# A change to a kernel

A Trainium2 kernel in Tile. Each change is traced through the code before it is run; then its result is given, and at the end why.

## The inputs

From the reference program:

~~~python
D_MODEL = 2048
BATCH = 1
SEQ = 512
DEPTH = 1
D_MIX = D_MODEL
D_SGU = D_MIX // 2
D_NA = D_MIX - D_SGU
SGU_CHUNK = 128
SGU_GROUP = 128
SGU_GROUPS = D_SGU // SGU_GROUP
NA_HEAD_DIM = 64
NA_HEADS = D_NA // NA_HEAD_DIM
GRID_W = 64
NA_KH_MAX = 8
NA_KW = 16
NA_QC = 16
NA_KC = NA_QC + NA_KW
IN_SPLITS = (D_SGU, 2 * D_SGU, 3 * D_SGU, 3 * D_SGU + D_NA, 3 * D_SGU + 2 * D_NA, 3 * D_SGU + 3 * D_NA)
D_IN = 3 * D_SGU + 4 * D_NA
DEEPNORM_ALPHA = (2 * DEPTH) ** 0.25
DEEPNORM_BETA = (8 * DEPTH) ** -0.25
ADA_SCALE = 0.1
LN_EPS = 1e-5
kernel_name = "hybrid_sgu_natten_deepnorm_adaln"
_first_inputs = setup_inputs
_narrow_inputs = setup_inputs
_drawn_inputs = setup_inputs
def setup_inputs(seed: int = 0) -> dict:
    key = jax.random.key(seed)
    ks = jax.random.split(key, 14)
    f32 = jnp.float32
    n = lambda k, s: jax.random.normal(k, s, f32)
    return {
        "x": n(ks[0], (BATCH, SEQ, D_MODEL)),
        "c": n(ks[1], (BATCH, D_MODEL)),
        "w_ada": n(ks[2], (DEPTH, D_MODEL, 3 * D_MODEL)) * (D_MODEL ** -0.5) * ADA_SCALE,
        "b_ada": n(ks[3], (DEPTH, 3 * D_MODEL)) * 0.01,
        "w_in": n(ks[4], (DEPTH, D_MODEL, D_IN)) * (D_MODEL ** -0.5),
        "sgu_norm_g": 1.0 + 0.02 * n(ks[5], (DEPTH, D_SGU)),
        "sgu_norm_b": 0.02 * n(ks[6], (DEPTH, D_SGU)),
        "w_spatial": n(ks[7], (DEPTH, SGU_GROUPS, SGU_CHUNK, SGU_CHUNK)) * (SGU_CHUNK ** -0.5),
        "b_spatial": 1.0 + 0.02 * n(ks[8], (DEPTH, SGU_GROUPS, SGU_CHUNK)),
        "rpb": 0.1 * n(ks[9], (DEPTH, NA_HEADS, 2 * NA_KH_MAX - 1, 2 * NA_KW - 1)),
        "w_out": n(ks[10], (DEPTH, D_MIX, D_MODEL)) * (D_MIX ** -0.5) * DEEPNORM_BETA,
        "ln_g": 1.0 + 0.02 * n(ks[11], (DEPTH, D_MODEL)),
        "ln_b": 0.02 * n(ks[12], (DEPTH, D_MODEL)),
    }
def setup_inputs(seed=0):
    import zlib
    import numpy as np
    out = dict(_first_inputs(seed))
    spreads = {}
    factors = {'b_ada': 8.0,
     'sgu_norm_g': 8.0,
     'sgu_norm_b': 8.0,
     'b_spatial': 8.0,
     'rpb': 8.0,
     'ln_g': 2.905,
     'ln_b': 2.906}
    for name, (base, spread) in spreads.items():
        noise = np.random.default_rng([zlib.crc32(name.encode()), seed]).standard_normal(out[name].shape)
        drawn = base * np.exp(spread * noise) if base else spread * noise
        out[name] = __import__('jax').numpy.asarray(drawn.astype(out[name].dtype))
    for name, factor in factors.items():
        out[name] = (out[name] * factor).astype(out[name].dtype)
    return out
def setup_inputs(seed=0):
    out = dict(_narrow_inputs(seed))
    wider = {'sgu_norm_g': 5.23,
     'sgu_norm_b': 5.03,
     'b_spatial': 5.85,
     'rpb': 4.42,
     'ln_g': 3.27,
     'ln_b': 3.27}
    for name, times in wider.items():
        mean = out[name].mean()
        out[name] = (mean + times * (out[name] - mean)).astype(out[name].dtype)
    return out
def setup_inputs(seed=0):
    import zlib
    import numpy as np
    out = dict(_drawn_inputs(seed))
    spreads = {}
    factors = {}
    for name, (base, spread) in spreads.items():
        noise = np.random.default_rng([zlib.crc32(name.encode()), seed]).standard_normal(out[name].shape)
        drawn = base * np.exp(spread * noise) if base else spread * noise
        out[name] = __import__('jax').numpy.asarray(drawn.astype(out[name].dtype))
    for name, factor in factors.items():
        out[name] = (out[name] * factor).astype(out[name].dtype)
    return out
~~~

## The kernel

This version passes the check below. Parts that the changes do not touch are left out, as marked.

~~~python
from contextlib import ExitStack
import concourse.bass as bass
import concourse.tile as tile
from concourse import mybir
from concourse.masks import make_identity
from concourse._compat import with_exitstack
F32 = mybir.dt.float32
F32R = mybir.dt.float32r
AF = mybir.ActivationFunctionType
ALU = mybir.AluOpType
AX = mybir.AxisListType
PSUM = bass.MemoryType.PSUM
P = 128
D = 2048
T = 512
NK = D // P
NT = T // P
ALPHA = 2.0 ** 0.25
EPS = 1e-5
DH = 64
RPB_LEN = 512
COL_U, COL_V, COL_ZA = 0, 1024, 2048
COL_Q, COL_K, COL_VB, COL_ZB = 3072, 4096, 5120, 6144
RAW = 4
RAWG = 2
ADA = 6
SETS = 3
V, U, ZA, VZ0, KQ0 = range(5)
SEGMENTS = [([0], [VZ0, V, U, ZA, KQ0]), ([1], [VZ0, V, U, ZA, KQ0]), ([2], [VZ0, V, U, ZA, KQ0]), ([3], [VZ0, V, U, ZA, KQ0]),
            ([4, 5], [VZ0, V, U, ZA, KQ0]), ([6, 7], [KQ0, V, U, VZ0, ZA])]
BEFORE_LAST = 5 * 6
AHEAD, PER_PAIR = 16, 16
LASTS = [0, 0, 1, 1, 1, 1, 1, 0, 1, 0]
PACE_FIRST = (1.5, 18)
PACES = [(1.2, 2.95), (1.2, 3.15), (1.2, 3.3), (1.2, 3.15)]
PACE_GATE = (1.6, 2)
SPLIT = [1280, 1280, 1280, 1536]
QUERIES = [(0, 192), (64, 320), (192, 448), (320, 512)]
SLOTS = [0, 192, 448, 704, 896]
def run(main, side, pace=1, start=0):
    for i, _ in enumerate(main):
        if i >= start:
            for _ in range(int((i - start + 1) / pace) - int((i - start) / pace)):
                next(side, None)
    for _ in side:
        pass
@with_exitstack
def hybrid_kernel(ctx: ExitStack, tc: tile.TileContext, x, c, w_ada, b_ada_cols, b_gate, w_in,
                  sgu_g, sgu_b, w_sp, b_sp, rpb, band_mask, w_out, ln_g, ln_b, out):
    nc = tc.nc
    pin = tc.keep_in_program_order
    const = ctx.enter_context(tc.tile_pool(name="const", bufs=1))
    wst = ctx.enter_context(tc.tile_pool(name="wst", bufs=3))
    ps_m = ctx.enter_context(tc.tile_pool(name="ps_m", bufs=4, space=PSUM))
    ps_x = ExitStack()
    ps_a = ps_x.enter_context(tc.tile_pool(name="ps_a", bufs=1, space=PSUM))
    rings = {"x": [ps_x.enter_context(tc.tile_pool(name="ps_x", bufs=2, space=PSUM))], "m": [ps_m]}
    turn = [0]
    def bank(ring="x"):
        turn[0] += ring == "m"
        pool = rings[ring][turn[0] % 5 == 0 if len(rings[ring]) > 1 else 0]
        return pool.tile([P, T], F32, name="ps" + ring, tag=ring)
    x_v = x.rearrange("(n p) d -> n p d", p=P)
# ... lines 64 to 67 left out
    c_sb = const.tile([P, NK], F32, name="c_sb")
    nc.sync.dma_start(out=c_sb, in_=c)
    bada = const.tile([P, 2, NK], F32, name="bada")
    nc.scalar.dma_start(out=bada, in_=b_ada_cols.rearrange("p (s k) -> p s k", s=2))
    nc.vector.tensor_scalar(out=bada[:, 1, :], in0=bada[:, 1, :], scalar1=1.0, scalar2=None, op0=ALU.add)
    one = const.tile([P, 1], F32, name="one")
    nc.vector.memset(one, 1.0)
    mask = const.tile([P, 160], F32, name="mask")
    nc.scalar.dma_start(out=mask, in_=band_mask)
    nc.scalar.activation(out=c_sb, in_=c_sb, func=AF.Silu)
    ident = const.tile([P, P], F32, name="ident")
    make_identity(nc, ident)
    mhalf = const.tile([P, 16], F32, name="mhalf")
    nc.vector.memset(mhalf, -0.5)
    h_hi = const.tile([P, NK, T], F32R, name="h_hi")
    h_lo = const.tile([P, NK, T], F32R, name="h_lo")
    gate1 = const.tile([P, D], F32, name="gate1")
    def tok(t):
        return slice(t * P, (t + 1) * P)
    def rsqrt_var(var, n, rstd):
        t = wst.tile([P, n], F32, name="vareps", tag="vareps", bufs=2)
        nc.vector.tensor_scalar(out=t, in0=var, scalar1=EPS, scalar2=None, op0=ALU.add)
        nc.gpsimd.tensor_tensor(out=rstd, in0=t, in1=mhalf[:, :n], op=ALU.pow)
    plan = []
    loaded = []
    ready = []
    at = [0, 0]
# ... lines 95 to 97 left out
    def plan_group(src, pieces, ks, lo):
        for k0 in ks:
            plan.append((src, k0, pieces, lo))
    def gate_part(step):
        return step // 2, slice((step % 2) * 1024, (step % 2 + 1) * 1024)
    def pump():
        while True:
            gate = at[0] < len(plan) and isinstance(plan[at[0]], int)
            room = (RAWG if gate else RAW) - sum(g == gate for g, _ in loaded)
            w_room = at[0] < len(plan) and room > 0
            a_room = bool(ada_before) and len(ada_tiles) < ADA
            if a_room and (ada_before[0] <= at[0] or not w_room):
                ada_load[0](ada_tiles)
                ada_before.pop(0)
            elif w_room and (not ada_before or ada_before[0] > at[0]):
                load_w()
            else:
                return
    def load_w():
        what = plan[at[0]]
        at[0] += 1
        if isinstance(what, int):
            j, cs = gate_part(what)
            raw = hold[0].tile([P, 1024], F32, name="rawg", tag="rawg", bufs=RAWG)
            nc.sync.dma_start(out=raw, in_=w_ada_v[:, j, 2 * D + cs.start:2 * D + cs.stop])
        else:
            src, k0, pieces, _ = what
            raw = wst.tile([P, 1024], F32, name="raw", tag="raw", bufs=RAW)
            o = 0
            for c0, w in pieces:
                nc.sync.dma_start(out=raw[:, o:o + 2 * w].rearrange("p (k w) -> p k w", k=2), in_=src[:, k0:k0 + 2, c0:c0 + w])
                o += 2 * w
        loaded.append((isinstance(what, int), raw))
    def split_w():
        pump()
        if not loaded:
            load_w()
        what = plan[at[1]]
        at[1] += 1
        raw = loaded.pop(0)[1]
        if isinstance(what, int):
            j, cs = gate_part(what)
            nc.vector.scalar_tensor_tensor(out=gate1[:, cs], in0=raw, scalar=c_sb[:, j:j + 1], in1=gate1[:, cs],
                                           op0=ALU.mult, op1=ALU.add)
            return
        _, k0, pieces, lo = what
        shape = [P, 1024]
        if len(plan) - 6 < at[1] <= len(plan) - 2:
            hi = hold[0].tile(shape, F32R, name="khi", tag="khi", bufs=4)
            low = hold[0].tile(shape, F32R, name="klo", tag="klo", bufs=4)
        else:
            if at[1] <= BEFORE_LAST and at[1] % (SETS + 1) == 0:
                hi, low = [hold[0].tile(shape, F32R, name=n, tag="extra", bufs=2) for n in ("xhi", "xlo")]
            else:
                hi = wst.tile(shape, F32R, name="whi", tag="whi", bufs=SETS)
                low = wst.tile(shape, F32R, name="wlo", tag="wlo", bufs=SETS)
        nc.scalar.copy(out=hi, in_=raw)
        eng = nc.gpsimd if lo == "pool" else nc.vector
        eng.tensor_tensor(out=low, in0=raw, in1=hi.bitcast(F32), op=ALU.subtract)
        ready.append((hi, low, k0, [w for _, w in pieces]))
    def next_ws(n):
        while at[1] < len(plan) and len(ready) < depth[0] + (at[1] < BEFORE_LAST):
            split_w()
        return [ready.pop(0) for _ in range(n)]
    def next_w():
        return next_ws(1)[0]
    def mm3(ps, wl, i, kl, chan_major, first, last, part=slice(0, T), of=lambda i: slice(i, T, 4)):
        hi, lo, k0, widths = wl
        kk = k0 + kl
        col, o = i * P if chan_major else part.start, 0
        for w in widths:
            if col < w:
                break
            col, o = col - w, o + 2 * w
        cs = slice(o + kl * w + col, o + kl * w + (col + P if chan_major else part.stop))
        if chan_major:
            trip = ((hi[:, cs], h_hi[:, kk, :]), (hi[:, cs], h_lo[:, kk, :]), (lo[:, cs], h_hi[:, kk, :]))
        else:
            t_hi, t_lo = h_hi[:, kk, of(i)], h_lo[:, kk, of(i)]
            trip = ((t_hi, hi[:, cs]), (t_hi, lo[:, cs]), (t_lo, hi[:, cs]))
        for j, (a, b) in enumerate(trip):
            nc.tensor.matmul(ps, lhsT=a, rhs=b, start=first and j == 0, stop=last and j == 2)
    def mm_vz(ps, wl, i, kl, first, last):
        if i >= 2:
            mm3(ps, wl, i, kl, True, first, last)
            return
        hi, lo, k0, (w, _) = wl
        cs = slice(kl * w, (kl + 1) * w)
        for t in range(2):
            a_hi, a_lo = [h[:, k0 + kl, tok(2 * i + t)] for h in (h_hi, h_lo)]
            for j, (a, b) in enumerate(((a_hi, hi), (a_hi, lo), (a_lo, hi))):
                nc.tensor.matmul(ps[:, t * w:(t + 1) * w], lhsT=a, rhs=b[:, cs], start=first and t == 0 and j == 0,
                                 stop=last and t == 1 and j == 2)
    def project(kind, evac):
        pss = [bank("m") for _ in range(4)]
        for ch in range(8):
            wl = next_w()
            for i in range(4):
                for kl in range(2):
                    ends = ch + kl == 0, ch == 7 and kl == 1
                    if kind == "vz":
                        mm_vz(pss[i], wl, i, kl, *ends)
                    else:
                        mm3(pss[i], wl, i, kl, kind == "c", *ends)
                if ch == 7:
                    evac(i, pss[i])
                yield
    KQS = [[(COL_K + q * 256, 256), (COL_Q + q * 256, 256)] for q in range(4)]
    VZS = [[(COL_VB + q * 256, 256), (COL_ZB + q * 256, 256)] for q in range(4)]
    EVEN = list(range(0, NK, 2))
    firsts = {V: [(COL_V, 512)], U: [(COL_U, 512)], ZA: [(COL_ZA, 512)], VZ0: VZS[0], KQ0: KQS[0]}
    for pairs, order in SEGMENTS:
        for q in order:
            plan_group(w_in_v, firsts[q], [2 * pair for pair in pairs], "pool")
    for q in range(1, 4):
        for pieces in (VZS[q], KQS[q]):
            for k in EVEN:
                plan_group(w_in_v, pieces, [k], "pool" if k == 12 else "dve")
    first_gate = len(plan) - 48
    for step in range(32):
        plan.insert(first_gate + (step // 2) * 5 + 3 * (step % 2), step)
    for col in (COL_V, COL_U, COL_ZA):
        plan_group(w_in_v, [(col + 512, 512)], EVEN, "dve")
    for cg in range(4):
        plan_group(w_out_v, [(cg * 512, 512)], [8, 10, 12, 14, 0, 2, 4, 6], "dve")
    ya = ctx.enter_context(tc.tile_pool(name="ya", bufs=1))
    y_a0 = ya.tile([P, 4, T], F32, name="y_a0")
    y_a0 = [y_a0[:, i, :] for i in range(4)]
    res = []
    def vz_products(wl, last, evac=None):
        for i in range(4):
            for kl in range(2):
                mm_vz(res[i], wl, i, kl, False, last and kl == 1)
            if last:
                evac(i, res[i])
            yield
    mid = ExitStack()
    spool = mid.enter_context(tc.tile_pool(name="spool", bufs=1))
    def room(i, dtype=F32):
        return spool.tile([P, 1024], dtype, name="s", tag=f"s{i}")
    def four(*rooms):
        return [t[:, i * T:(i + 1) * T] for t in map(room, rooms) for i in range(2)]
    acc_v = four(0, 1)
    acc_z = four(2, 3)
    yb = mid.enter_context(tc.tile_pool(name="yb", bufs=1))
    y_b = [[t[:, i, :] for i in range(4)] for t in [yb.tile([P, 4, T], F32, name=f"y_b{i}") for i in range(2)]]
    accs = {V: (acc_v, False), U: (y_a0, True), ZA: (acc_z, True), KQ0: (y_b[1], True)}
    with tc.tile_pool(name="ph1", bufs=1) as ph1:
        hold[0] = ph1
        ada_groups = [(0, 1), (1, 1)] + [(k, 2) for k in EVEN[1:]]
        ada_plan = [(k0, nk, j0, 4 // nk) for k0, nk in ada_groups for j0 in range(0, NK, 4 // nk)]
        ada_at = [0]
        def load_ada(tiles):
            k0, nk, j0, step = ada_plan[ada_at[0]]
            ada_at[0] += 1
            w = nk * P
            wt = ph1.tile([P, step, 2, w], F32, name="wada", tag="ada", bufs=ADA)
            for s in range(2):
                nc.sync.dma_start(out=wt[:, :, s, :],
                                  in_=w_ada_v[:, j0:j0 + step, s * D + k0 * P:s * D + k0 * P + w])
            tiles.append(wt)
        ada_load[0] = load_ada
        for k0, nk in ada_groups:
            ada_before += [2 if k0 == 1 else 5 * k0 // 2] * (4 * nk)
        def ada_next():
            if not ada_tiles:
                pump()
            return ada_tiles.pop(0)
        modc = ph1.tile([P, 2, NK], F32, name="modc")
        xt = ph1.tile([P, NT, D], F32, name="xt")
        scratch = [gate1[:, i * T:(i + 1) * T] for i in range(4)]
        acc_ps = [ps_a.tile([P, T], F32, name=f"ada{i}") for i in range(2)]
        def ada_dve(k0, nk):
            w = nk * P
            step = 4 // nk
            part = [t[:, :2 * w].rearrange("p (s w) -> p s w", s=2) for t in acc_ps]
            for j0 in range(0, NK, step):
                wt = ada_next()
                for j in range(j0, j0 + step):
                    cj = c_sb[:, j:j + 1]
                    acc = part[j % 2]
                    if j < 2:
                        nc.vector.tensor_scalar(out=acc, in0=wt[:, j - j0], scalar1=cj, scalar2=None, op0=ALU.mult)
                    else:
                        nc.vector.scalar_tensor_tensor(out=acc, in0=wt[:, j - j0], scalar=cj, in1=acc, op0=ALU.mult, op1=ALU.add)
                pump()
                yield
            even, both = [scratch[i][:, :2 * w].rearrange("p (s w) -> p s w", s=2) for i in range(2)]
            nc.scalar.copy(out=even, in_=part[0])
            nc.vector.tensor_tensor(out=both, in0=part[1], in1=even, op=ALU.add)
            pc = acc_ps[0][:, T - 2:] if nk == 1 else bank()[:, :2 * nk]
            pc = pc.rearrange("p (s k) -> p s k", s=2)
            for s in range(2):
                for i in range(nk):
                    nc.tensor.matmul(pc[:, s, i:i + 1], lhsT=both[:, s, i * P:(i + 1) * P], rhs=one, start=True, stop=True)
            nc.vector.tensor_tensor(out=modc[:, :, k0:k0 + nk], in0=pc, in1=bada[:, :, k0:k0 + nk], op=ALU.add)
            yield
        def make_h(kk, direct=False):
            xn = xt[:, :, kk * P:(kk + 1) * P]
            h_hi_k, h_lo_k = [h[:, kk, :].rearrange("p (n k) -> p n k", n=NT) for h in (h_hi, h_lo)]
            sc, bi = modc[:, 1, kk:kk + 1], modc[:, 0, kk:kk + 1]
            if direct:
                nc.scalar.activation(out=h_hi_k, in_=xn, func=AF.Identity, scale=sc, bias=bi)
                pin(nc.vector.tensor_scalar(out=xn, in0=xn, scalar1=sc, scalar2=bi, op0=ALU.mult, op1=ALU.add))
            else:
                nc.scalar.activation(out=xn, in_=xn, func=AF.Identity, scale=sc, bias=bi)
                nc.scalar.copy(out=h_hi_k, in_=xn)
            nc.vector.tensor_tensor(out=h_lo_k, in0=xn, in1=h_hi_k.bitcast(F32), op=ALU.subtract)
        def prepare():
            for k0, nk in ada_groups:
                yield from ada_dve(k0, nk)
                for kk in range(k0, k0 + nk):
                    make_h(kk, k0 < 2)
                    yield
        prep = prepare()
        def advance(n):
            for _ in range(n):
                next(prep, None)
        mv = ph1.tile([P, NT, 2], F32, name="mv")
        rstd = ph1.tile([P, NT], F32, name="rstd")
        for n in range(NT):
            for i in range(0, D, 1024):
                nc.sync.dma_start(out=xt[:, n, i:i + 1024], in_=x_v[n][:, i:i + 1024])
        def first_norm(n):
            xn = xt[:, n, :]
            st = ph1.tile([P, 4, 6], F32, name="st", tag="st", bufs=2)
            for i in range(4):
                nc.vector.bn_stats(out=st[:, i, :], in_=xn[:, i * 512:(i + 1) * 512])
            nc.vector.bn_aggr(out=mv[:, n, :], in_=st)
            nc.gpsimd.tensor_scalar(out=mv[:, n, 0:1], in0=mv[:, n, 0:1], scalar1=-1.0, scalar2=0.0, op0=ALU.mult, op1=ALU.add)
            nc.gpsimd.tensor_scalar(out=rstd[:, n:n + 1], in0=mv[:, n, 1:2], scalar1=1.0, scalar2=EPS, op0=ALU.mult, op1=ALU.add)
            nc.gpsimd.tensor_tensor(out=rstd[:, n:n + 1], in0=rstd[:, n:n + 1], in1=mhalf[:, 0:1], op=ALU.pow)
            for q in range(4):
                cs = slice(q * T, (q + 1) * T)
                nc.gpsimd.tensor_scalar(out=xn[:, cs], in0=xn[:, cs], scalar1=mv[:, n, 0:1], scalar2=rstd[:, n:n + 1],
                                        op0=ALU.add, op1=ALU.mult)
                pt = bank("m").rearrange("p (i k) -> p i k", i=4)
                for i in range(4):
                    nc.tensor.transpose(pt[:, i, :], xn[:, q * T + i * P:q * T + (i + 1) * P], ident)
                nc.scalar.copy(out=xn[:, cs].rearrange("p (i k) -> p i k", i=4), in_=pt)
                yield
        for n in range(NT - 1):
            for _ in first_norm(n):
                pass
        lasts = first_norm(NT - 1)
        for what in LASTS:
            next(prep if what else lasts, None)
        res += [bank("m") for _ in range(4)]
        turn[0] = 4
        def sum_evac(q, i, ps, first):
            acc = accs[q][0][i]
            if first:
                nc.scalar.copy(out=acc, in_=ps)
            elif q in (ZA, KQ0):
                part = scratch[2 + i % 2]
                nc.scalar.copy(out=part, in_=ps)
                nc.gpsimd.tensor_tensor(out=acc, in0=part, in1=acc, op=ALU.add)
            else:
                nc.vector.tensor_tensor(out=acc, in0=ps, in1=acc, op=ALU.add)
        def sums(q, wls, i, first):
            ps = bank()
            for n, wl in enumerate(wls):
                for kl in range(2):
                    mm3(ps, wl, i, kl, accs[q][1], n + kl == 0, n == len(wls) - 1 and kl == 1)
                if n < len(wls) - 1:
                    yield
            sum_evac(q, i, ps, first)
            yield
        def first_segment():
            wz, wv = next_ws(2)
            for i in range(4):
                mm_vz(res[i], wz, i, 0, True, False)
            two = [bank() for _ in range(2)]
            for i in range(2):
                mm3(two[i], wv, i, 0, False, True, False)
            advance(6)
            for i in range(4):
                mm_vz(res[i], wz, i, 1, False, False)
            yield
            for i in range(2):
                mm3(two[i], wv, i, 1, False, False, True)
                sum_evac(V, i, two[i], True)
                yield
            for i in range(2, 4):
                yield from sums(V, [wv], i, True)
            for q in SEGMENTS[0][1][2:]:
                wls = next_ws(1)
                for i in range(4):
                    yield from sums(q, wls, i, True)
        def segment(s):
            pairs, order = SEGMENTS[s]
            for q in order:
                if q == VZ0:
                    for _ in pairs:
                        yield from vz_products(next_w(), False)
                else:
                    wls = next_ws(len(pairs))
                    for i in range(4):
                        yield from sums(q, wls, i, False)
        steps, taken, total = 0, 0, 11 * (len(EVEN) - 1)
        for s in range(len(SEGMENTS) - 1):
            for _ in (segment(s) if s else first_segment()):
                steps += 1
                at_least = steps * 11 / AHEAD if steps <= AHEAD else 11 + (steps - AHEAD) * 11 / PER_PAIR
                while taken < min(total, int(at_least)):
                    advance(1)
                    taken += 1
        advance(total)
    ps_x.close()
    ps_x = ExitStack()
    rings["x"][0] = ps_x.enter_context(tc.tile_pool(name="ps_x1", bufs=4, space=PSUM))
    nc.gpsimd.memset(gate1, 0.0)
    nc.scalar.dma_start(out=gate1[0:1, :], in_=b_gate)
    def sgu(half, v, y, gB, bB, wsT, bs, sv):
        hs = slice(half * 512, (half + 1) * 512)
        wsT, bs, sv = [t.rearrange("p (g q) -> p g q", g=4) for t in (wsT, bs, sv)]
        nc.scalar.dma_start(out=gB, in_=sgu_g[:, hs].to_broadcast([P, 512]))
        nc.scalar.dma_start(out=bB, in_=sgu_b[:, hs].to_broadcast([P, 512]))
        nc.scalar.dma_start(out=wsT, in_=w_sp[:, half * 4:(half + 1) * 4, :])
        nc.scalar.dma_start(out=bs, in_=b_sp[:, hs].rearrange("o (g p) -> o g p", g=4).to_broadcast([P, 4, P]))
        for n in range(4):
            mvs = wst.tile([P, 4, 2], F32, name="mvs", tag="mvs", bufs=2)
            rs = wst.tile([P, 4], F32, name="rss", tag="rss", bufs=2)
            st = wst.tile([P, 4, 6], F32, name="sts", tag="sts", bufs=2)
            for g in range(4):
                nc.vector.bn_stats(out=st[:, g, :], in_=v[n][:, tok(g)])
                nc.vector.bn_aggr(out=mvs[:, g, :], in_=st[:, g, :])
            rsqrt_var(mvs[:, :, 1], 4, rs)
            yield
            for g in range(4):
                nc.vector.tensor_scalar(out=v[n][:, tok(g)], in0=v[n][:, tok(g)], scalar1=mvs[:, g, 0:1],
                                        scalar2=rs[:, g:g + 1], op0=ALU.subtract, op1=ALU.mult)
            nc.gpsimd.tensor_tensor(out=v[n], in0=v[n], in1=gB, op=ALU.mult)
            nc.gpsimd.tensor_tensor(out=v[n], in0=v[n], in1=bB, op=ALU.add)
            yield
        yield
        for g in range(4):
            ps = bank()
            for n in range(4):
                nc.tensor.matmul(ps[:, tok(n)], lhsT=v[n][:, tok(g)], rhs=wsT[:, g, :], start=True, stop=True)
            nc.vector.tensor_tensor(out=sv, in0=ps.rearrange("p (n q) -> p n q", n=4),
                                    in1=bs[:, g:g + 1, :].to_broadcast([P, 4, P]), op=ALU.add)
            yg = y[g].rearrange("p (q n) -> p n q", n=4)
            nc.vector.tensor_tensor(out=yg, in0=sv, in1=yg, op=ALU.mult)
            yield
    att_ctx = ExitStack()
    att = att_ctx.enter_context(tc.tile_pool(name="att", bufs=2))
    hold[0] = att
    def evac_kq(kq):
        k2, klo, q2 = kq
        half = [slice(0, 64), slice(64, 128)]
        def f(i, ps):
            pr = i % 2
            for hd in range(2):
                own, other = half[hd], half[1 - hd]
                if i < 2:
                    t = k2[:, 2 * pr + hd, :]
                    nc.scalar.copy(out=t[own], in_=ps[own])
                    nc.scalar.copy(out=t[other], in_=ps[own])
                    nc.vector.tensor_tensor(out=klo[own, 2 * pr + hd, :], in0=ps[own], in1=t[own].bitcast(F32), op=ALU.subtract)
                else:
                    t = q2[:, 2 * pr + hd, :]
                    nc.scalar.copy(out=t[own], in_=ps[own])
                    nc.vector.tensor_tensor(out=t[other], in0=ps[own], in1=t[own].bitcast(F32), op=ALU.subtract)
        return f
    def y_slot(qi, pr):
        return y_b[qi // 2][(qi % 2) * 2 + pr]
    def evac_vz(qi, vb):
        def f(i, ps):
            if i >= 2:
                nc.scalar.activation(out=y_slot(qi, i - 2), in_=ps, func=AF.Silu)
            else:
                nc.scalar.copy(out=vb[:, 2 * i:2 * i + 2, :], in_=ps.rearrange("p (t c) -> p t c", t=2))
        return f
    v_hi = att.tile([P, 4, 4, P], F32R, name="v_hi", bufs=1)
    v_lo = att.tile([P, 4, 4, 64], F32R, name="v_lo", bufs=1)
    nc.vector.memset(v_hi[:, :, :, 64:].bitcast(F32), 1.0)
    klo = att.tile([P, 4, T], F32R, name="klo", bufs=1)
    for hd in range(2):
        nc.gpsimd.memset(klo[64 - 64 * hd:128 - 64 * hd, hd::2, :].bitcast(F32), 0.0)
    def attention(qi, kq, vb):
        k2, klo, q2 = kq
        def scores(pr, hd, s, top):
            h = 2 * pr + hd
            tt = att.tile([P, 256], F32, name="tt", tag="tt")
            nc.scalar.dma_start(out=tt, in_=rpb[qi * 4 + h])
            bm = att.tile([P, 640], F32, name="bm", tag="bm", bufs=2)
# ... lines 485 to 504 left out
        def ends(a):
            n = a.shape[-1] // 64
            return a.rearrange("p (i k) -> p i k", k=64)[:, 0:n:n - 1]
        def maxima(top, out):
            nc.vector.transpose(out, top)
            r = att.tile([P, 32], F32, name="r", tag="rr", bufs=1)
            nc.vector.tensor_reduce(out=r, in_=out.rearrange("p (b k) -> p b k", k=32), axis=AX.X, op=ALU.max)
            yield
            g = att.tile([32, 4, 32], F32, name="g", tag="g", bufs=1)
            for q in range(4):
                nc.vector.tensor_copy(out=g[:, q], in_=r[32 * q:32 * q + 32])
            m = att.tile([P, 32], F32, name="m", tag="m", bufs=1)
# ... lines 517 to 524 left out
        def shift(s, m):
            twice = s[:, 64:832].rearrange("p (i b k) -> p i b k", i=3, b=2)
            mid = m[:, 64:448].rearrange("p (i o k) -> p i o k", i=3, o=1).to_broadcast([P, 3, 2, P])
            nc.gpsimd.tensor_tensor(out=twice, in0=twice, in1=mid, op=ALU.subtract)
            nc.gpsimd.tensor_tensor(out=ends(s), in0=ends(s), in1=ends(m), op=ALU.subtract)
        def values(pr, hd, hi, lo, sums):
            h = 2 * pr + hd
            ps = bank()
            for t in range(4):
                q, sl = slice(*QUERIES[t]), slice(SLOTS[t], SLOTS[t + 1])
                nc.tensor.matmul(ps[:, q], lhsT=v_hi[:, t, h, :], rhs=hi[:, sl], start=t == 0, stop=False, skip_group_check=True)
                nc.tensor.matmul(ps[0:64, q], lhsT=v_lo[:, t, h, :], rhs=hi[:, sl], start=False, stop=False, skip_group_check=True)
                nc.tensor.matmul(ps[:, q], lhsT=v_hi[:, t, h, :], rhs=lo[:, sl], start=False, stop=t == 3, skip_group_check=True)
            nc.vector.transpose(sums, ps[64:128])
            return ps
        vv = vb.rearrange("p t (h c) -> p t h c", h=4)
        nc.scalar.copy(out=v_hi[:, :, :, 0:64], in_=vv)
        nc.vector.tensor_tensor(out=v_lo, in0=vv, in1=v_hi[:, :, :, 0:64].bitcast(F32), op=ALU.subtract)
        for pr in range(2):
            last = qi == 3 and pr == 1
            sc = [room(0), att.tile([P, 1024], F32, name="s", tag="vb", bufs=1) if last else room(1)]
            sc = [t[:, :SLOTS[4]] for t in sc]
            x = att.tile([P, 2, 2 * T], F32, name="x", tag="hi", bufs=1)
# ... lines 548 to 554 left out
            hi = att.tile([P, 2, 2 * T], F32R, name="hi", tag="hi", bufs=1)
# ... lines 556 to 566 left out
            w = att.tile([P, T], F32, name="w", tag="w", bufs=1)
# ... lines 568 to 571 left out
            rec = att.tile([P, 16, 1], F32, name="rec", tag="r", bufs=1)
            nc.vector.reciprocal(out=rec, in_=w.rearrange("p (b k) -> p b k", k=32)[:, :, 0:1])
            wide = att.tile([P, T], F32, name="wide", tag="hi", bufs=1)
# ... lines 575 to 580 left out
            yield
            nc.gpsimd.tensor_tensor(out=y_slot(qi, pr), in0=w, in1=y_slot(qi, pr), op=ALU.mult)
            yield
    def kq_tile():
        return (att.tile([P, 4, T], F32R, name="k2", tag="k2", bufs=1), klo,
                att.tile([P, 4, T], F32R, name="q2", tag="q2", bufs=1))
    def vb_tile():
        return att.tile([P, 4, 256], F32, name="vb", tag="vb", bufs=1)
    vb, kq = vb_tile(), kq_tile()
    def last_segment():
        pairs, order = SEGMENTS[-1]
        for q in order:
            pss = None if q == VZ0 else [bank() for _ in range(4)]
            for n, pair in enumerate(pairs):
                wl, last = next_w(), n == len(pairs) - 1
                if q == VZ0:
                    yield from vz_products(wl, last, evac_vz(0, vb))
                    continue
                for i in range(4):
                    for kl in range(2):
                        mm3(pss[i], wl, i, kl, accs[q][1], n + kl == 0, last and kl == 1)
                    if last:
                        acc = accs[q][0][i]
                        nc.vector.tensor_tensor(out=acc, in0=pss[i], in1=acc, op=ALU.add)
                        if q == KQ0:
                            evac_kq(kq)(i, acc)
                        elif q == ZA:
                            nc.scalar.activation(out=acc, in_=acc, func=AF.Silu)
                            nc.vector.tensor_tensor(out=y_a0[i], in0=y_a0[i], in1=acc, op=ALU.mult)
                        else:
                            nc.scalar.activation(out=acc, in_=acc, func=AF.Gelu)
                    yield
    run(last_segment(), sgu(0, acc_v, y_a0, *y_b[1], y_b[0][3]), *PACE_FIRST)
    ps_x.close()
    rings["x"][0] = ctx.enter_context(tc.tile_pool(name="ps_x2", bufs=3, space=PSUM))
    rings["m"].append(ctx.enter_context(tc.tile_pool(name="ps_m5", bufs=1, space=PSUM)))
    for qi in range(1, 4):
        side = attention(qi - 1, kq, vb)
        vb = vb_tile()
        def both():
            yield from project("vz", evac_vz(qi, vb))
            yield from project("c", evac_kq(next_kq))
        next_kq = kq = kq_tile()
        run(both(), side, *PACES[qi - 1])
    def gate_sum(pool):
        ones = pool.tile([P, P], F32R, name="ones")
        nc.vector.memset(ones.bitcast(F32), 1.0)
        for i in range(4):
            part = gate1[:, i * T:(i + 1) * T]
            hi, lo = [pool.tile([P, T], F32R, name=f"g{n}", tag=f"g{n}", bufs=2) for n in ("hi", "lo")]
            nc.scalar.copy(out=hi, in_=part)
            nc.vector.tensor_tensor(out=lo, in0=part, in1=hi.bitcast(F32), op=ALU.subtract)
            yield
            pg = bank()
            nc.tensor.matmul(pg, lhsT=ones, rhs=hi, start=True, stop=False)
            nc.tensor.matmul(pg, lhsT=ones, rhs=lo, start=False, stop=True)
            nc.vector.tensor_scalar(out=part, in0=pg, scalar1=1.0, scalar2=None, op0=ALU.add)
            yield
    last_att = attention(3, kq, vb)
    v1, y_a1 = [], []
    def gelu_to(tiles, rooms):
        def f(i, ps):
            if i % 2 == 0:
                tiles.extend(four(rooms[i // 2]))
            nc.scalar.activation(out=tiles[i], in_=ps, func=AF.Gelu)
        return f
    def last_two():
        yield from project("t", gelu_to(v1, (1, 3)))
        yield from project("c", gelu_to(y_a1, (0, 2)))
    run(last_two(), last_att, *PACES[3])
    att_ctx.close()
    with tc.tile_pool(name="sg1", bufs=1) as sg:
        gtiles = [sg.tile([P, 512], F32, name=f"sgp{i}") for i in range(5)]
        def gate_and_sgu():
            yield from sgu(1, v1, y_a1, *gtiles)
            yield from gate_sum(sg)
        def evac_za(i, ps):
            zt = sg.tile([P, T], F32, name="zt", tag="zt", bufs=2)
            nc.scalar.activation(out=zt, in_=ps, func=AF.Silu)
            nc.vector.tensor_tensor(out=y_a1[i], in0=y_a1[i], in1=zt, op=ALU.mult)
# ... lines 661 to 666 left out
    with tc.tile_pool(name="ph3", bufs=1) as ph3:
        xr = ph3.tile([P, NT, D], F32, name="xr")
        for n in range(NT):
            nc.scalar.dma_start(out=xr[:, n, :], in_=x_v[n])
        gl = ph3.tile([P, D], F32, name="gl")
        bl = ph3.tile([P, D], F32, name="bl")
        nc.scalar.dma_start(out=gl, in_=ln_g.to_broadcast([P, D]))
        nc.scalar.dma_start(out=bl, in_=ln_b.to_broadcast([P, D]))
        st = ph3.tile([P, NT, 5, 6], F32, name="st3")
        mv = ph3.tile([P, NT, 2], F32, name="mv3")
        rs = ph3.tile([P, NT], F32, name="rs3")
        hold[0] = ph3
        def evac_o(t, c0, ps, n):
            cs = slice(c0, c0 + ps.shape[-1])
            tmp = ph3.tile([P, T], F32, name="tmpo", tag="tmpo", bufs=2)[:, :ps.shape[-1]]
            nc.vector.tensor_tensor(out=tmp, in0=ps, in1=gate1[:, cs], op=ALU.mult)
            nc.vector.scalar_tensor_tensor(out=xr[:, t, cs], in0=xr[:, t, cs], scalar=ALPHA, in1=tmp, op0=ALU.mult, op1=ALU.add)
            nc.vector.bn_stats(out=st[:, t, n, :], in_=xr[:, t, cs])
        def finish(t):
            nc.vector.bn_aggr(out=mv[:, t, :], in_=st[:, t, :5 if t == NT - 1 else 4])
            rsqrt_var(mv[:, t, 1:2], 1, rs[:, t:t + 1])
            nb = ph3.tile([P, 1], F32, name="nb", tag="nb", bufs=2)
# ... lines 689 to 702 left out
        def out_w(ch):
            wl = next_w()
            return wl[:2] + (2 * ch,) + wl[3:]
        WHOLE, HALVES = [slice(0, T)], [slice(0, T // 2), slice(T // 2, T)]
# ... lines 707 to 710 left out
            def products(t, i, wl, ch):
                for kl in range(2):
                    mm3(pss[t][i], wl, t, kl, False, ch + kl == 0, ch == 7 and kl == 1, parts[t][i], tok)
            def evac(t, i):
                evac_o(t, cg * T + parts[t][i].start, pss[t][i], cg + i)
# ... lines 716 to 734 left out
_INS = ["x", "c", "w_ada", "b_ada_cols", "b_gate", "w_in", "sgu_g", "sgu_b", "w_sp", "b_sp", "rpb", "band_mask", "w_out", "ln_g", "ln_b"]
def _band_mask(np):
    m = np.full((8, 16, 80), -1e30, np.float32)
    for c in range(16):
        for o, first, n, edge in ((0, 0, 24, range(8)), (24, -8, 32, ()), (56, -8, 24, range(8, 16))):
            for i in range(n):
                q = first + i
                if q in edge or -8 <= c - q <= 7:
                    m[:, c, o + i] = 0.0
    return np.broadcast_to(_keys(m).reshape(128, 10, 1, 8), (128, 10, 2, 8)).reshape(128, 160)
def _keys(a):
    rest = a.shape[2:]
    return a.reshape(4, 2, 2, 8, -1).transpose(2, 1, 3, 0, 4).reshape(128, *rest)
# ... lines 748 to 775 left out
def kernel(**inputs):
# ... lines 777 to 782 left out
    for name in _INS:
        a = _np.ascontiguousarray(laid[name])
        arrays[f"in_{name}_dram"] = a
        args.append(nc.dram_tensor(f"in_{name}_dram", a.shape, mybir.dt.from_np(a.dtype), kind="ExternalInput").ap())
    args.append(nc.dram_tensor("out_0_dram", (512, 2048), F32, kind="ExternalOutput").ap())
# ... lines 788 to 793 left out
~~~

## The check

Each version is built for the chip and then run in the instruction-level simulator with its race detector on. The run must end, and the outputs must be finite and agree with the reference within bounds. A version can fail by a data race, a semaphore race, a deadlock, NaN or inf, wrong values, a read of memory that it has not written, or a refusal by the build. The simulator fills memory that was never written with NaN and refuses most reads of bytes that still belong to an earlier tile. Tile gives a tile its slot at its first write; tiles of one tag take their slots in the order in which the code first writes them, while other ready work may be reordered; a deadlock over slots is found when the kernel is built.

## Change 1, to the kernel above

~~~diff
--- before.py
+++ after.py
@@ -29,9 +29,10 @@
 SEGMENTS = [([0], [VZ0, V, U, ZA, KQ0]), ([1], [VZ0, V, U, ZA, KQ0]), ([2], [VZ0, V, U, ZA, KQ0]), ([3], [VZ0, V, U, ZA, KQ0]),
             ([4, 5], [VZ0, V, U, ZA, KQ0]), ([6, 7], [KQ0, V, U, VZ0, ZA])]
 BEFORE_LAST = 5 * 6
+FIRST_GATE = 56
 AHEAD, PER_PAIR = 16, 16
-LASTS = [0, 0, 1, 1, 1, 1, 1, 0, 1, 0]
-PACE_FIRST = (1.5, 18)
+LASTS = [1, 1, 0, 0, 0, 0, 1, 1, 1, 1]
+PACE_FIRST = (1.5, 19)
 PACES = [(1.2, 2.95), (1.2, 3.15), (1.2, 3.3), (1.2, 3.15)]
 PACE_GATE = (1.6, 2)
 SPLIT = [1280, 1280, 1280, 1536]
@@ -103,7 +104,7 @@
     def pump():
         while True:
             gate = at[0] < len(plan) and isinstance(plan[at[0]], int)
-            room = (RAWG if gate else RAW) - sum(g == gate for g, _ in loaded)
+            room = (RAWG if gate else RAW - 1) - sum(g == gate for g, _ in loaded)
             w_room = at[0] < len(plan) and room > 0
             a_room = bool(ada_before) and len(ada_tiles) < ADA
             if a_room and (ada_before[0] <= at[0] or not w_room):
@@ -137,8 +138,8 @@
         raw = loaded.pop(0)[1]
         if isinstance(what, int):
             j, cs = gate_part(what)
-            nc.vector.scalar_tensor_tensor(out=gate1[:, cs], in0=raw, scalar=c_sb[:, j:j + 1], in1=gate1[:, cs],
-                                           op0=ALU.mult, op1=ALU.add)
+            pin(nc.vector.scalar_tensor_tensor(out=gate1[:, cs], in0=raw, scalar=c_sb[:, j:j + 1], in1=gate1[:, cs],
+                                               op0=ALU.mult, op1=ALU.add))
             return
         _, k0, pieces, lo = what
         shape = [P, 1024]
@@ -213,11 +214,10 @@
         for pieces in (VZS[q], KQS[q]):
             for k in EVEN:
                 plan_group(w_in_v, pieces, [k], "pool" if k == 12 else "dve")
-    first_gate = len(plan) - 48
-    for step in range(32):
-        plan.insert(first_gate + (step // 2) * 5 + 3 * (step % 2), step)
     for col in (COL_V, COL_U, COL_ZA):
         plan_group(w_in_v, [(col + 512, 512)], EVEN, "dve")
+    for step in range(32):
+        plan.insert(FIRST_GATE + (step // 2) * 5 + 3 * (step % 2), step)
     for cg in range(4):
         plan_group(w_out_v, [(cg * 512, 512)], [8, 10, 12, 14, 0, 2, 4, 6], "dve")
     ya = ctx.enter_context(tc.tile_pool(name="ya", bufs=1))
@@ -267,31 +267,45 @@
         xt = ph1.tile([P, NT, D], F32, name="xt")
         scratch = [gate1[:, i * T:(i + 1) * T] for i in range(4)]
         acc_ps = [ps_a.tile([P, T], F32, name=f"ada{i}") for i in range(2)]
-        def ada_dve(k0, nk):
-            w = nk * P
-            step = 4 // nk
-            part = [t[:, :2 * w].rearrange("p (s w) -> p s w", s=2) for t in acc_ps]
-            for j0 in range(0, NK, step):
+        def ada_tensor(kk):
+            pc = [t[:, T - 2 + kk:T - 1 + kk] for t in acc_ps]
+            for j0 in range(0, NK, 4):
                 wt = ada_next()
-                for j in range(j0, j0 + step):
-                    cj = c_sb[:, j:j + 1]
-                    acc = part[j % 2]
+                for j in range(j0, j0 + 4):
+                    for s in range(2):
+                        nc.tensor.matmul(pc[s], lhsT=wt[:, j - j0, s, :], rhs=c_sb[:, j:j + 1], start=j == 0, stop=j == NK - 1)
+                pump()
+                yield
+            for s in range(2):
+                nc.vector.tensor_tensor(out=modc[:, s, kk:kk + 1], in0=pc[s], in1=bada[:, s, kk:kk + 1], op=ALU.add)
+            yield
+        def ada_vector(k0, before):
+            even, both = scratch[:2]
+            for j0 in range(0, NK, 2):
+                wt = ada_next()
+                for j in range(j0, j0 + 2):
+                    cj, acc = c_sb[:, j:j + 1], acc_ps[j % 2]
                     if j < 2:
                         nc.vector.tensor_scalar(out=acc, in0=wt[:, j - j0], scalar1=cj, scalar2=None, op0=ALU.mult)
                     else:
-                        nc.vector.scalar_tensor_tensor(out=acc, in0=wt[:, j - j0], scalar=cj, in1=acc, op0=ALU.mult, op1=ALU.add)
+                        nc.vector.scalar_tensor_tensor(out=even if j == NK - 2 else acc, in0=wt[:, j - j0], scalar=cj, in1=acc,
+                                                       op0=ALU.mult, op1=ALU.add)
                 pump()
                 yield
-            even, both = [scratch[i][:, :2 * w].rearrange("p (s w) -> p s w", s=2) for i in range(2)]
-            nc.scalar.copy(out=even, in_=part[0])
-            nc.vector.tensor_tensor(out=both, in0=part[1], in1=even, op=ALU.add)
-            pc = acc_ps[0][:, T - 2:] if nk == 1 else bank()[:, :2 * nk]
-            pc = pc.rearrange("p (s k) -> p s k", s=2)
+                if j0 == 2 * (k0 > 4):
+                    yield from before
+            nc.vector.tensor_tensor(out=both, in0=acc_ps[1], in1=even, op=ALU.add)
+            yield
+        def ada_end(k0):
+            pc = bank()[:, :4].rearrange("p (s k) -> p s k", s=2)
             for s in range(2):
-                for i in range(nk):
-                    nc.tensor.matmul(pc[:, s, i:i + 1], lhsT=both[:, s, i * P:(i + 1) * P], rhs=one, start=True, stop=True)
-            nc.vector.tensor_tensor(out=modc[:, :, k0:k0 + nk], in0=pc, in1=bada[:, :, k0:k0 + nk], op=ALU.add)
-            yield
+                for i in range(2):
+                    nc.tensor.matmul(pc[:, s, i:i + 1], lhsT=scratch[1][:, (2 * s + i) * P:(2 * s + i + 1) * P], rhs=one, start=True, stop=True)
+            nc.vector.tensor_tensor(out=modc[:, :, k0:k0 + 2], in0=pc, in1=bada[:, :, k0:k0 + 2], op=ALU.add)
+            yield
+            for kk in range(k0, k0 + 2):
+                make_h(kk)
+                yield
         def make_h(kk, direct=False):
             xn = xt[:, :, kk * P:(kk + 1) * P]
             h_hi_k, h_lo_k = [h[:, kk, :].rearrange("p (n k) -> p n k", n=NT) for h in (h_hi, h_lo)]
@@ -304,17 +318,22 @@
                 nc.scalar.copy(out=h_hi_k, in_=xn)
             nc.vector.tensor_tensor(out=h_lo_k, in0=xn, in1=h_hi_k.bitcast(F32), op=ALU.subtract)
         def prepare():
-            for k0, nk in ada_groups:
-                yield from ada_dve(k0, nk)
-                for kk in range(k0, k0 + nk):
-                    make_h(kk, k0 < 2)
-                    yield
+            for kk in range(2):
+                yield from ada_tensor(kk)
+                make_h(kk, True)
+                yield
+            before = iter(())
+            for k0 in EVEN[1:]:
+                yield from ada_vector(k0, before)
+                before = ada_end(k0)
+            yield from before
         prep = prepare()
         def advance(n):
             for _ in range(n):
                 next(prep, None)
         mv = ph1.tile([P, NT, 2], F32, name="mv")
         rstd = ph1.tile([P, NT], F32, name="rstd")
+        nb = ph1.tile([P, NT], F32, name="nb")
         for n in range(NT):
             for i in range(0, D, 1024):
                 nc.sync.dma_start(out=xt[:, n, i:i + 1024], in_=x_v[n][:, i:i + 1024])
@@ -327,10 +346,15 @@
             nc.gpsimd.tensor_scalar(out=mv[:, n, 0:1], in0=mv[:, n, 0:1], scalar1=-1.0, scalar2=0.0, op0=ALU.mult, op1=ALU.add)
             nc.gpsimd.tensor_scalar(out=rstd[:, n:n + 1], in0=mv[:, n, 1:2], scalar1=1.0, scalar2=EPS, op0=ALU.mult, op1=ALU.add)
             nc.gpsimd.tensor_tensor(out=rstd[:, n:n + 1], in0=rstd[:, n:n + 1], in1=mhalf[:, 0:1], op=ALU.pow)
+            nc.gpsimd.tensor_scalar(out=nb[:, n:n + 1], in0=mv[:, n, 0:1], scalar1=rstd[:, n:n + 1], scalar2=0.0, op0=ALU.mult, op1=ALU.add)
             for q in range(4):
                 cs = slice(q * T, (q + 1) * T)
-                nc.gpsimd.tensor_scalar(out=xn[:, cs], in0=xn[:, cs], scalar1=mv[:, n, 0:1], scalar2=rstd[:, n:n + 1],
-                                        op0=ALU.add, op1=ALU.mult)
+                if q == 1:
+                    nc.scalar.activation(out=xn[:, cs], in_=xn[:, cs], func=AF.Identity, scale=rstd[:, n:n + 1], bias=nb[:, n:n + 1])
+                else:
+                    eng = nc.vector if q == 2 or q == 3 == n else nc.gpsimd
+                    eng.tensor_scalar(out=xn[:, cs], in0=xn[:, cs], scalar1=mv[:, n, 0:1], scalar2=rstd[:, n:n + 1],
+                                      op0=ALU.add, op1=ALU.mult)
                 pt = bank("m").rearrange("p (i k) -> p i k", i=4)
                 for i in range(4):
                     nc.tensor.transpose(pt[:, i, :], xn[:, q * T + i * P:q * T + (i + 1) * P], ident)
@@ -344,24 +368,24 @@
             next(prep if what else lasts, None)
         res += [bank("m") for _ in range(4)]
         turn[0] = 4
-        def sum_evac(q, i, ps, first):
+        def sum_evac(q, i, ps, seg):
             acc = accs[q][0][i]
-            if first:
+            if seg == 0:
                 nc.scalar.copy(out=acc, in_=ps)
-            elif q in (ZA, KQ0):
+            elif q == ZA and seg < 4:
                 part = scratch[2 + i % 2]
                 nc.scalar.copy(out=part, in_=ps)
                 nc.gpsimd.tensor_tensor(out=acc, in0=part, in1=acc, op=ALU.add)
             else:
                 nc.vector.tensor_tensor(out=acc, in0=ps, in1=acc, op=ALU.add)
-        def sums(q, wls, i, first):
+        def sums(q, wls, i, seg):
             ps = bank()
             for n, wl in enumerate(wls):
                 for kl in range(2):
                     mm3(ps, wl, i, kl, accs[q][1], n + kl == 0, n == len(wls) - 1 and kl == 1)
                 if n < len(wls) - 1:
                     yield
-            sum_evac(q, i, ps, first)
+            sum_evac(q, i, ps, seg)
             yield
         def first_segment():
             wz, wv = next_ws(2)
@@ -376,14 +400,14 @@
             yield
             for i in range(2):
                 mm3(two[i], wv, i, 1, False, False, True)
-                sum_evac(V, i, two[i], True)
+                sum_evac(V, i, two[i], 0)
                 yield
             for i in range(2, 4):
-                yield from sums(V, [wv], i, True)
+                yield from sums(V, [wv], i, 0)
             for q in SEGMENTS[0][1][2:]:
                 wls = next_ws(1)
                 for i in range(4):
-                    yield from sums(q, wls, i, True)
+                    yield from sums(q, wls, i, 0)
         def segment(s):
             pairs, order = SEGMENTS[s]
             for q in order:
@@ -393,7 +417,7 @@
                 else:
                     wls = next_ws(len(pairs))
                     for i in range(4):
-                        yield from sums(q, wls, i, False)
+                        yield from sums(q, wls, i, s)
         steps, taken, total = 0, 0, 11 * (len(EVEN) - 1)
         for s in range(len(SEGMENTS) - 1):
             for _ in (segment(s) if s else first_segment()):
@@ -408,7 +432,7 @@
     rings["x"][0] = ps_x.enter_context(tc.tile_pool(name="ps_x1", bufs=4, space=PSUM))
     nc.gpsimd.memset(gate1, 0.0)
     nc.scalar.dma_start(out=gate1[0:1, :], in_=b_gate)
-    def sgu(half, v, y, gB, bB, wsT, bs, sv):
+    def sgu(half, v, y, gB, bB, wsT, bs, sv, ring="x"):
         hs = slice(half * 512, (half + 1) * 512)
         wsT, bs, sv = [t.rearrange("p (g q) -> p g q", g=4) for t in (wsT, bs, sv)]
         nc.scalar.dma_start(out=gB, in_=sgu_g[:, hs].to_broadcast([P, 512]))
@@ -432,7 +456,7 @@
             yield
         yield
         for g in range(4):
-            ps = bank()
+            ps = bank(ring)
             for n in range(4):
                 nc.tensor.matmul(ps[:, tok(n)], lhsT=v[n][:, tok(g)], rhs=wsT[:, g, :], start=True, stop=True)
             nc.vector.tensor_tensor(out=sv, in0=ps.rearrange("p (n q) -> p n q", n=4),
@@ -610,7 +634,7 @@
                         else:
                             nc.scalar.activation(out=acc, in_=acc, func=AF.Gelu)
                     yield
-    run(last_segment(), sgu(0, acc_v, y_a0, *y_b[1], y_b[0][3]), *PACE_FIRST)
+    run(last_segment(), sgu(0, acc_v, y_a0, *y_b[1], y_b[0][3], "m"), *PACE_FIRST)
     ps_x.close()
     rings["x"][0] = ctx.enter_context(tc.tile_pool(name="ps_x2", bufs=3, space=PSUM))
     rings["m"].append(ctx.enter_context(tc.tile_pool(name="ps_m5", bufs=1, space=PSUM)))
~~~

### Trace

1. The hunks, in order.
 - Constants: `FIRST_GATE = 56`; `LASTS` reordered; `PACE_FIRST` 18→19. `AHEAD, PER_PAIR = 16, 16` stays as context.
 - `pump`: room for tag "raw" 4→3.
 - `split_w`: the gate accumulate is wrapped in `pin`.
 - Plan: the 32 gate steps are inserted after V/U/ZA, from 56.
 - `ada_dve` is split into `ada_tensor` (PSUM columns 510 and 511 of both `acc_ps` banks), `ada_vector` (`acc_ps`, `scratch[0]`, `scratch[1]`) and `ada_end` (a bank of ring "x", `modc`, `make_h`).
 - `prepare`: each `ada_end` but the last is deferred into the next `ada_vector`.
 - `first_norm`: new tile `nb`; q = 1 on ScalarE; q = 2, and q = 3 of the last n, on VectorE.
 - `sum_evac`/`sums`: the flag becomes a segment number; KQ0 goes to VectorE.
 - `sgu`: a `ring` argument; the first call uses "m".

2. Gate plan. SEGMENTS give 4·5 + 10 + 10 = 40 entries, the q loop adds 48 (88), V/U/ZA add 24 (112). The last insert is at 56 + 75 + 3 = 134, with length then 144; 31 gates precede it, so 103 weights do too. Weights 96 to 103 are U. Do any gates run after `att_ctx.close()`? The last U weight follows gate 31, and it is split inside `last_two()`, while `hold[0]` is `att`. The total stays 176 with w_out, so the `len(plan) - 6` test picks the same entries. The largest `ada_before` is 5·14//2 = 35, below 56. This closes on `yield from project("c", gelu_to(y_a1, (0, 2)))`.

3. Raw room. At most three "raw" tiles sit in `loaded`, with `bufs=RAW` at four. `if not loaded: load_w()` still guarantees a tile. Fewer tiles ahead cannot overfill the tag.

4. `LASTS`. Six ones and four zeros, as before. Ones 1–2 are trips j0 = 0 and 4 of `ada_tensor(0)`. The zeros run q = 0..3 of the last norm. The next two ones are trips 8 and 12, then the `modc` adds, then `make_h(0)`. Does `make_h(0)` read `xt` before the last norm writes it? All four zeros precede it, so no.

5. `ada_tensor`. lhsT is `wt[:, j - j0, s, :]`, [128,128] with nk = 1, and rhs is `c_sb[:, j:j + 1]`; out is [128,1]. Do the two open groups clear each other's bits? `pc[0]` and `pc[1]` lie in two separate `acc_ps` tiles, hence separate banks. The Trainium skill states that `first_mm` clears only the bank written, on the quadrants written. For kk = 1, column 510 keeps its data and has been read already. The `modc` adds take one PSUM input each, which VectorE allows.

6. `ada_vector` arithmetic. j = 14 writes `even` from `acc_ps[0]` plus its product; j = 15 ends `acc_ps[1]`; `both` adds one PSUM and one SBUF input. The sum is complete. `in0=wt[:, j - j0]` is [P,2,256] while `acc` is [P,512]: equal counts, both contiguous. Whether the builder insists on equal shapes is not shown, so nothing rests on it. `scratch[1]` is rewritten only at the end of the next round, after its `ada_end` has been written.

7. How many `next` calls does the new `prepare` need? kk = 0 takes 4 + 1 + 1 = 6 (from `LASTS`), and kk = 1 takes 6, from `advance(6)` in `first_segment`. Counting from there:
 - calls 1–8: trips j0 = 0, 2, ..., 14 of `ada_vector(2)`;
 - call 9: `both`;
 - call 10: trip j0 = 0 of `ada_vector(4)`;
 - call 11: k0 = 4 gives `2 * (k0 > 4)` = 0, so `yield from before` enters `ada_end(2)`: matmuls and `modc`;
 - call 12: `make_h(2)`;
 - call 13: `make_h(3)`.
 The old form took 8 + 1 + 2 = 11 calls to finish both.

8. How many calls are made before segment 1? `first_segment` yields once after the kl = 1 products, twice in the `two` loop, twice for i = 2, 3 of V, and 3·4 for U, ZA, KQ0 (each `sums` has one weight, so one yield). That is 17. The driver advances to `int(at_least)`: at step 16, 16·11/16 = 11; at step 17, 11 + 1·11/16 = 11.69, so 11. The old count of 11 met the old need exactly. The new need is 13, and `taken` is 11.

9. Is a read of h[2] reached at that point? The generator ends after step 17, and `segment(1)` starts with no advance between. Its order begins with VZ0: `yield from vz_products(next_w(), False)`. Plan entry 5 is segment 1's VZ0 with k0 = 2. Trip i = 0 runs `mm_vz(res[0], wl, 0, kl, ...)` for kl = 0 and 1, reading `h[:, k0 + kl, tok(2 * i + t)]` for `h_hi` and `h_lo`, columns 2 and 3, before its first yield. The writers, `make_h(2)` and `make_h(3)`, are calls 12 and 13. Even step 18 gives only 11 + 2·11/16 = 12.37, so 12.

10. Could anything else have filled those bytes, or could the scheduler put the write first? `h_hi` and `h_lo` are `const` tiles with one buffer, written only by `make_h`. The read precedes the write in the code, so the tracked dependency makes the later write wait for the read. No reordering repairs it. `next_w()` calls `split_w` and `pump`, which load `wada` tiles but advance no `prep`.

11. Later trips. Segment 1 has 20 steps, ending at 37: 11 + 21·11/16 = 25.4, so 25. `make_h(5)` is call 9 + 12 + 2 + 3 = 26. Segment 2 also starts one call short. `advance(total)` at the end drains the remainder, but too late.

12. Remaining hunks. `nb` is −mean·rstd, written on GpSimd before the ScalarE read. `sum_evac` for KQ0 reads one PSUM input on VectorE. `sgu(..., "m")`: ring "m" has four bufs, `res` holds all four, and VZ0 comes fourth in the last order. Could the sgu bank wait on `res` while TensorE stalls ahead of the VZ0 products? Main yields in the last segment are KQ0 8, V 8, U 8, VZ0 8, ZA 8. From i = 19 the side gets int((i−18)/1.5) calls in all; its first bank is call 10, at i = 33, after VZ0's last trip at i = 31. The four evacuations are written by then, so this closes.

13. Weighing. The read of `h_hi`/`h_lo` columns 2 and 3 ahead of their only writer is certain on every schedule. It comes early, at the first product of segment 1. Memory never written holds NaN in the simulator, so NaN would follow into `res`, but the unwritten read is met first. The shape question in step 6 is the only earlier doubt, and it rests on unseen builder behaviour. The forecast is failure by a read of memory never written.

Verdict before the run: it reads memory that it has not written, or goes out of bounds (chance of passing: 5 in 100).

### Result

The version read memory that it had not written, or went out of bounds.

~~~text
RuntimeError: Attempt to read data for sbuf tensor h_hi_87 (id: 12) accessed memory that's uninitialized
~~~

## Trying a fix

Steps 7 to 9 found this fault: the message's `h_hi_87` is `h_hi`, whose columns 2 and 3 segment 1 reads after 11 calls, while `make_h(3)` is call 13. The driver's schedule must follow the new call count, 12 a pair, in every segment.

~~~diff
--- before.py
+++ after.py
@@ -419,9 +419,9 @@
                     for i in range(4):
                         yield from sums(q, wls, i, s)
-        steps, taken, total = 0, 0, 11 * (len(EVEN) - 1)
+        steps, taken, total = 0, 0, 12 * (len(EVEN) - 1)
         for s in range(len(SEGMENTS) - 1):
             for _ in (segment(s) if s else first_segment()):
                 steps += 1
-                at_least = steps * 11 / AHEAD if steps <= AHEAD else 11 + (steps - AHEAD) * 11 / PER_PAIR
+                at_least = steps * 14 / AHEAD if steps <= AHEAD else 14 + (steps - AHEAD) * 12 / PER_PAIR
                 while taken < min(total, int(at_least)):
                     advance(1)
~~~

After steps 17, 37, 57, 77 and 81 the driver has made 14, 29, 44, 59 and 62 calls; the reads need 13, 26, 38, 50 and 62. All 84 calls are done before the last segment. `ada_end(2)` takes its bank at step 13, after both banks of `two` are evacuated. The exact fit at 81 and a fault hidden behind the first one, such as a race, are what remains. Chance of passing: 84 in 100.

The patched version passed the check.

The run confirms that the new pace supplies every `h_hi` and `h_lo` column before its read in the simulator; the patched version was not run on a chip. The patch cures the order and keeps all of the change. No spare call is left at step 81, so other edits to `SEGMENTS`, `AHEAD` or `PER_PAIR` need a recount. The other hunks passed only together, so none is proven alone.

## Why change 1 failed

The rule comes from the check: for a matmul such as these products, memory that was never written may not be read, and a later write of the same bytes in the code cannot supply an earlier read.

Before the change each pair after the first took 8 + 1 + 2 = 11 calls with both `make_h` calls at the end, which matched the pace of 11.

A chip would be harmed too: by the code the matmul precedes the first writer, `make_h`, and accumulates products of stale bytes into `res` (not run).

The trace in hindsight. The forecast was right, and steps 7 to 9 decided it. One side claim is too wide: step 10 says that `h_hi` and `h_lo` are written only by `make_h`. The output products go through `out_w` and `mm3`, which read the same tiles against `w_out`, so later left-out lines very likely write the mixed values there. Such writes would come after the projections, so the conclusion of step 10 stands.

Step 11's second shortage, 25 calls against 26 before segment 2, is real; the patched version has 29. The trace did not follow the pace to segment 4, where the old pace gives 55 calls after step 81 and the second pair of `[4, 5]` needs 62.

The doubt in step 6 over [P,2,256] against [P,512] rested on unseen builder behaviour; the patched version keeps those lines and passes.

To carry over. When a change defers work inside a generator that a paced driver advances, recount the calls up to each producer's write and compare them with the calls made before each consumer's first read, at every segment start and for each later pair.
